# Two-layer transformer trunk with gated FFNs, three-branch mixer and cross-attention

A Trainium2 kernel in Tile, and a series of changes to it. Each change is traced through the code, then its result is given.

Each of the two layers runs a gated FFN, a mixer of sparse attention, stick-breaking attention and convolution, a cross-attention and a second FFN, each ending in a residual and layer norm. Operands are split into a float32r high and low part, and `mm3` sums three matmuls into a PSUM bank; most FFN blocks use seven quadrant products instead of eight. Weights are staged through "wst" tiles into "wh" and "wl" pairs, while activations live in the tags "A", "B", "C", "D", "T" and "G" of pool `ar`, whose slot counts stand in `NBUF`. VectorE, ScalarE and GpSimd do the elementwise work. Tile derives all semaphores from the tile accesses, and a tile's slot returns to its tag after the tile's last reader.

## The inputs

The reference program's inputs, by name, type and shape:

~~~text
x: float32 [1, 512, 1024]
mem: float32 [1, 256, 1024]
ln_g: float32 [2, 4, 1024]
ln_b: float32 [2, 4, 1024]
ffn_w_in: float32 [2, 2, 1024, 5632]
ffn_w_out: float32 [2, 2, 2816, 1024]
w_mix_in: float32 [2, 1024, 7368]
b_gate: float32 [2, 3, 1024]
kv_norm_g: float32 [2, 128]
w_uk: float32 [2, 8, 64, 128]
w_uv: float32 [2, 8, 128, 64]
conv_w: float32 [2, 3, 512]
w_branch: float32 [2, 3, 512, 1024]
w_mix_out: float32 [2, 1024, 1024]
xa_wq: float32 [2, 1024, 512]
xa_wkv: float32 [2, 1024, 1024]
xa_wo: float32 [2, 512, 1024]
rel_bias: float32 [32, 8]
~~~

## The kernel

This version passes the check below.

~~~python
import math
from contextlib import ExitStack
import concourse.bass as bass
import concourse.tile as tile
from concourse import mybir
from concourse._compat import with_exitstack
F32 = mybir.dt.float32
F32R = mybir.dt.float32r
AF = mybir.ActivationFunctionType
OP = mybir.AluOpType
AX = mybir.AxisListType
DEPTH, S, D, M = 2, 512, 1024, 256
DFF = 2816
NJ = DFF // 128
NT = S // 128
KD = D // 128
H = 8
HX = 4
EPS = 1e-5
ALPHA = (2 * DEPTH) ** 0.25
IDX_SCALE = (8 ** -0.5) * (64 ** -0.5)
TOPK = 128
FAR = 1e30
LOW = 1e38
TAKEN = -3e38
CUT = -2e38
SKEW = 384
@with_exitstack
def trunk_kernel(ctx: ExitStack, tc: tile.TileContext, x_in, xt_in, mem_in, ln_g, ln_b, ffn_in, ffn_out,
                 mix_in, b_gate, kv_g, w_u, conv_w, branch, mix_out, xa_q, xa_k, xa_v, xa_o,
                 rel_bias, onehot, out):
    nc = tc.nc
    V, A, G, PE = nc.vector, nc.scalar, nc.gpsimd, nc.tensor
    consts = ctx.enter_context(tc.tile_pool(name="consts", bufs=1))
    big = ctx.enter_context(tc.tile_pool(name="big", bufs=1))
    wp = ctx.enter_context(tc.tile_pool(name="wp", bufs=1))
    ar = ctx.enter_context(tc.tile_pool(name="ar", bufs=1))
    small = ctx.enter_context(tc.tile_pool(name="small", bufs=8))
    psum = ctx.enter_context(tc.tile_pool(name="psum", bufs=1, space=bass.MemoryType.PSUM))
    dram = ctx.enter_context(tc.tile_pool(name="dram", bufs=1, space=bass.MemoryType.DRAM))
    NBUF = {"A": 28, "B": 14, "C": 8, "D": 4, "T": 4, "G": 3}
    NBANK = {"Z": 2, "O": 2, "X": 2, "P": 2}
    def sb(tag, dt=F32, shape=(128, 512)):
        return ar.tile(list(shape), dt, name=f"a{tag}", tag=tag, bufs=NBUF[tag])
    def pair(tag, shape=(128, 512)):
        return sb(tag, F32R, shape), sb(tag, F32R, shape)
    def bank(tag, shape=(128, 512)):
        return psum.tile(list(shape), F32, name=f"p{tag}", tag=tag, bufs=NBANK[tag])
    def sm(n=1, tag="s1"):
        return small.tile([128, n], F32, name=tag, tag=tag, bufs=8 if tag in ("mx", "sums", "m8") else 4)
    def f(ap):
        return ap.bitcast(F32)
    def mm3(o, lhs, rhs, start, stop, late_rhs=False):
        lh, ll = lhs
        rh, rl = rhs
        PE.matmul(o, lh, rh, start=start, stop=False)
        if late_rhs:
            PE.matmul(o, ll, rh, start=False, stop=False)
            PE.matmul(o, lh, rl, start=False, stop=stop)
        else:
            PE.matmul(o, lh, rl, start=False, stop=False)
            PE.matmul(o, ll, rh, start=False, stop=stop)
    def split(dst, src):
        h, l = dst
        A.copy(h, src)
        V.tensor_sub(l, src, f(h))
    def cut(hl, *idx):
        return tuple(t[idx] for t in hl)
    def wst(n=1024):
        return wp.tile([128, 1152], F32, name="wst", tag="wst", bufs=3)[:, :n]
    def load_unit(src):
        st = wst()
        nc.sync.dma_start(st, src)
        return st
    def unit_pieces(src, n):
        st = wst()
        hl = [wp.tile([128, 1024], F32R, name=t, tag=t, bufs=4) for t in ("wh", "wl")]
        for i in range(n):
            c = (slice(None), slice(i * 1024 // n, (i + 1) * 1024 // n))
            nc.sync.dma_start(st[c], src[c])
            split(cut(hl, *c), st[c])
            yield hl
    def unit(src, ahead=3000):
        with tc.high_priority(offset=ahead):
            st = load_unit(src)
            h = wp.tile([128, 1024], F32R, name="wh", tag="wh", bufs=4)
            l = wp.tile([128, 1024], F32R, name="wl", tag="wl", bufs=4)
            A.copy(h, st)
            V.tensor_sub(l, st, f(h))
        return h, l
    ident = consts.tile([128, 128], F32, name="ident")
    G.memset(ident, 0.0)
    G.affine_select(out=ident, in_=ident, pattern=[[-1, 128]], compare_op=OP.not_equal, fill=1.0,
                    base=0, channel_multiplier=1)
    lowmask = consts.tile([128, 128], F32, name="lowmask")
    G.memset(lowmask, 0.0)
    G.affine_select(out=lowmask, in_=lowmask, pattern=[[-1, 128]], compare_op=OP.is_ge, fill=LOW,
                    base=0, channel_multiplier=1)
    neghalf = consts.tile([128, 4], F32, name="neghalf")
    G.memset(neghalf, -0.5)
    bg = consts.tile([128, DEPTH, 3, KD], F32, name="bg")
    nc.gpsimd.dma_start(bg, b_gate)
    G.tensor_scalar(bg, bg, 0.5, None, op0=OP.mult)
    cw = consts.tile([128, DEPTH, 3, 4], F32, name="cw")
    nc.gpsimd.dma_start(cw, conv_w)
    kvg = consts.tile([128, DEPTH, 128], F32, name="kvg")
    nc.gpsimd.dma_start(kvg, bass.AP(tensor=kv_g.tensor, offset=kv_g.offset,
                                     ap=[[0, 128], [128, DEPTH], [1, 128]]))
    X = {}
    def load_x():
        for tb in range(NT):
            for hf in range(2):
                X[tb, hf] = sb("A")
                nc.scalar.dma_start(X[tb, hf], x_in[tb * 128:(tb + 1) * 128, hf * 512:(hf + 1) * 512])
    xT = {}
    def new_xT():
        xT["h"] = big.tile([128, KD, S], F32R, name="xTh", tag="xTh")
        xT["l"] = big.tile([128, KD, S], F32R, name="xTl", tag="xTl")
    xr = {}
    def build_xT(tb, tag="X", raw=False):
        for c2 in range(2):
            p = bank(tag, (128, 4, 128))
            for i in range(4):
                PE.transpose(p[:, i, :], X[tb, c2][:, i * 128:(i + 1) * 128], ident)
            s = (slice(None), slice(4 * c2, 4 * c2 + 4), slice(tb * 128, (tb + 1) * 128))
            split((xT["h"][s], xT["l"][s]), p)
            for kp in (2 * c2, 2 * c2 + 1) if raw else ():
                if tb % 2 == 0:
                    xr[tb // 2, kp] = sb("A", shape=(128, 2, 256))
                A.copy(xr[tb // 2, kp][:, :, tb % 2 * 128:tb % 2 * 128 + 128], p[:, kp % 2 * 2:kp % 2 * 2 + 2, :])
    def proj(ps, w, t0=0, n=S):
        for k in range(KD):
            mm3(ps[:, t0:t0 + n], cut(w, slice(None), slice(k * 128, (k + 1) * 128)),
                (xT["h"][:, k, t0:t0 + n], xT["l"][:, k, t0:t0 + n]), k == 0, k == KD - 1)
    def proj_first(blocks):
        for t0 in (0, 256):
            for ps, w in blocks:
                proj(ps, w, t0, 256)
    vdr = dram.tile([H, 128, SKEW], F32, name="vdr")
    vrow = dram.tile([H, SKEW], F32, name="vrow")
    def bias_rows():
        oh = sb("T")[:32, :SKEW]
        nc.gpsimd.dma_start(oh, onehot)
        ohr = sb("T", F32R)[:32, :SKEW]
        V.tensor_copy(ohr, oh)
        rb = sb("T")[:32, :128]
        G.memset(rb, 0.0)
        nc.gpsimd.dma_start(rb[:, :H], rel_bias)
        rbs = cut(pair("G"), slice(0, 32), slice(0, 128))
        split(rbs, rb)
        p = bank("X")
        for i in range(2):
            PE.matmul(p[:, :SKEW], rbs[i], ohr, start=i == 0, stop=i == 1)
        t = sb("T")
        A.copy(t[:H, :SKEW], p[:H, :SKEW])
        far = sm(1, "far")
        V.tensor_copy(far[:H], t[:H, 0:1])
        V.tensor_scalar(t[:H, :SKEW], t[:H, :SKEW], far[:H], -1.0, op0=OP.subtract, op1=OP.mult)
        nc.gpsimd.dma_start(vrow, t[:H, :SKEW])
        nc.gpsimd.dma_start(vdr, vrow[:, None, :].to_broadcast([H, 128, SKEW]))
    def ln_load(l, i):
        gb = []
        for src in (ln_g, ln_b):
            for hf in range(2):
                t = sb("T")
                nc.scalar.dma_start(t, bass.AP(tensor=src.tensor, offset=src.offset + (l * 4 + i) * D + hf * 512,
                                               ap=[[0, 128], [1, 512]]))
                gb.append(t)
        return gb
    def resid(tb, hf, ps, coef, st):
        V.scalar_tensor_tensor(X[tb, hf], ps, coef, X[tb, hf], op0=OP.mult, op1=OP.add)
        V.bn_stats(st[:, hf, :], X[tb, hf])
    def layer_norm(tb, st, gb, final, tag="X", raw=False):
        mv = sm(2, "mv")
        V.bn_aggr(mv, st)
        rs = sm(1, "rs")
        G.tensor_scalar(rs, mv[:, 1:2], EPS / (ALPHA * ALPHA), None, op0=OP.add)
        G.tensor_tensor(rs, rs, neghalf[:, :1], op=OP.pow)
        for hf in range(2):
            c = slice(hf * 512, (hf + 1) * 512)
            V.scalar_tensor_tensor(X[tb, hf], X[tb, hf], mv[:, 0:1], gb[hf], op0=OP.subtract, op1=OP.mult)
            V.scalar_tensor_tensor(X[tb, hf], X[tb, hf], rs, gb[2 + hf], op0=OP.mult, op1=OP.add)
            if final:
                nc.scalar.dma_start(out[tb * 128:(tb + 1) * 128, c], X[tb, hf])
        if not final:
            build_xT(tb, tag, raw)
    def out_blocks(lhs, src, coef, l, i):
        nu = len(lhs) // 2
        gb = ln_load(l, i)
        new_xT()
        ws = [[unit(src(hf, u)) for u in range(nu)] for hf in range(2)]
        for tb in range(NT):
            st = small.tile([128, 2, 6], F32, name="st", tag="st", bufs=6)
            for hf in range(2):
                acc = bank("PZOX"[tb])
                for j in range(2 * nu):
                    mm3(acc, cut(lhs[j], slice(None), slice(tb * 128, (tb + 1) * 128)),
                        cut(ws[hf][j // 2], slice(None), slice(j % 2 * 512, (j % 2 + 1) * 512)),
                        j == 0, j == 2 * nu - 1)
                resid(tb, hf, acc, coef, st)
            layer_norm(tb, st, gb, False, "XPOX"[tb], True)
    def out_product(n, lhs_of, src, coef, l, i, hold, final=False, raw=False):
        lhs = []
        nu = n // 2
        sts = [small.tile([128, 2, 6], F32, name="st", tag="st", bufs=6) for _ in range(NT)]
        def step(acc, tb, u, w):
            for i2 in range(2):
                j = 2 * u + i2
                mm3(acc, cut(lhs[j], slice(None), slice(tb * 128, (tb + 1) * 128)),
                    cut(w, slice(None), slice(i2 * 512, (i2 + 1) * 512)), j == 0, j == n - 1)
        for hf in range(2):
            if hf == 1:
                gb = ln_load(l, i)
            accs = [bank("ZZOO"[tb]) for tb in range(NT)]
            held = []
            for u in range(nu):
                w = unit(src(hf, u))
                if hf == 0:
                    lhs += [lhs_of(2 * u), lhs_of(2 * u + 1)]
                if hf == 1 and u >= nu - hold:
                    held.append((u, w))
                    continue
                for tb in range(NT):
                    step(accs[tb], tb, u, w)
            if hf == 1 and not final:
                new_xT()
            for tb in range(NT):
                for u, w in held:
                    step(accs[tb], tb, u, w)
                resid(tb, hf, accs[tb], coef, sts[tb])
                if hf == 1:
                    layer_norm(tb, sts[tb], gb, final, "PXXX"[tb], raw)
    def token_sums():
        T = [[pair("B" if i < 3 or kp == 0 else "C", (128, 2, 256)) for kp in range(2)] for i in range(4)]
        t = [[sb("A", shape=(128, 2, 256)) for _ in range(2)] for _ in range(4)]
        for i in range(4):
            for kp in range(2):
                x11, x12, x21, x22 = xr[0, kp], xr[1, kp], xr[0, 2 + kp], xr[1, 2 + kp]
                if i == 0:
                    V.tensor_sub(t[0][kp], x11, x12)
                elif i == 1:
                    V.scalar_tensor_tensor(t[1][kp], t[0][kp], -1.0, x22, op0=OP.mult, op1=OP.subtract)
                elif i == 2:
                    V.tensor_sub(t[2][kp], x22, x12)
                else:
                    V.scalar_tensor_tensor(t[3][kp], t[1][kp], -1.0, x21, op0=OP.mult, op1=OP.subtract)
                split(T[i][kp], t[i][kp])
        xr.clear()
        return T
    def weight_sums(src_a, src_b):
        with tc.high_priority(offset=3000):
            lo, hi = (slice(None), slice(0, 512)), (slice(None), slice(512, 1024))
            a = load_unit(src_a)
            b = load_unit(src_b)
            b1 = b[hi]
            wa, s12, s34 = ([wp.tile([128, 1024], F32R, name=t, tag=t, bufs=4) for t in ("wh", "wl")]
                            for _ in range(3))
            split(wa, a)
            s1, s3 = sb("T"), sb("T")
            V.tensor_add(s1, b[lo], b[hi])
            V.tensor_add(s3, a[lo], b[lo])
            s2, s4 = sb("T"), sb("T")
            V.tensor_add(s2, s1, a[lo])
            split(cut(s12, *hi), s2)
            split(cut(s12, *lo), s1)
            split(cut(s34, *lo), s3)
            V.tensor_add(s4, a[hi], s2)
            split(cut(s34, *hi), s4)
            w22 = pair("D")
            split(w22, b1)
        return {"11": cut(wa, *lo), "12": cut(wa, *hi), "22": w22, "s1": cut(s12, *lo), "s2": cut(s12, *hi),
                "s3": cut(s34, *lo), "s4": cut(s34, *hi)}
    def glu(j, pa, pb, gT):
        t = sb("G")
        A.activation(t, pa, AF.Silu)
        gT.append(sb("A" if j < 20 else "C"))
        V.tensor_mul(gT[j], pb, t)
    def ffn(l, k, final=False, pre=None):
        gT = []
        first = []
        for j in range(2):
            for ab in range(2):
                first.append((bank("PZ"[j]), pre.pop(0) if pre else unit(ffn_in[l, k, j, ab])))
        T = token_sums()
        proj_first(first)
        for j in range(2):
            glu(j, first[2 * j][0], first[2 * j + 1][0], gT)
        def plain(j, tag):
            ps = []
            for ab in range(2):
                w = unit(ffn_in[l, k, j, ab])
                ps.append(bank(tag))
                proj(ps[-1], w)
            glu(j, ps[0], ps[1], gT)
        def product(o, w, rhs):
            for kb in range(4):
                mm3(o, cut(w, slice(None), slice(kb * 128, kb * 128 + 128)), rhs(kb),
                    kb == 0, kb == 3)
        def quadrant(kh, th):
            return lambda kb: tuple(xT[c][:, 4 * kh + kb, th * 256:th * 256 + 256] for c in "hl")
        def token_sum(i):
            return lambda kb: cut(T[i][kb // 2], slice(None), kb % 2, slice(None))
        plain(2, "P")
        for j in range(3, NJ - 1):
            w = weight_sums(ffn_in[l, k, j, 0], ffn_in[l, k, j, 1])
            p1, p26, p57, p34 = (bank(t, (128, 2, 256)) for t in "PXZO")
            s, t1, t2, t3 = (sb(t, shape=(128, 2, 256)) for t in "CGCG")
            product(p1[:, 0, :], w["11"], quadrant(0, 0))
            A.copy(s[:, 0, :], p1[:, 0, :])
            product(p26[:, 1, :], w["s2"], token_sum(1))
            product(p26[:, 0, :], w["12"], quadrant(1, 0))
            V.tensor_add(t1, p26, s[:, 0:1, :].to_broadcast([128, 2, 256]))
            A.activation(t1[:, 0, :], t1[:, 0, :], AF.Silu)
            product(p57[:, 0, :], w["s1"], token_sum(0))
            product(p57[:, 1, :], w["s3"], token_sum(2))
            V.tensor_add(t2, p57, t1[:, 1:2, :].to_broadcast([128, 2, 256]))
            V.tensor_add(s[:, 1, :], p57[:, 0, :], t2[:, 1, :])
            product(p34[:, 0, :], w["s4"], quadrant(1, 1))
            product(p34[:, 1, :], w["22"], token_sum(3))
            V.tensor_add(t3, p34, t2)
            A.activation(t3[:, 0, :], t3[:, 0, :], AF.Silu)
            gT.append(sb("A" if j < 20 else "C"))
            V.scalar_tensor_tensor(gT[j][:, :256], t3[:, 1, :], -1.0, t1[:, 0, :], op0=OP.mult, op1=OP.mult)
            V.scalar_tensor_tensor(gT[j][:, 256:], s[:, 1, :], -1.0, t3[:, 0, :], op0=OP.mult, op1=OP.mult)
            if l == 0 and k == 0 and j == 6:
                load_x()
        plain(NJ - 1, "X")
        if l == 0 and k == 0:
            bias_rows()
        def parts(j):
            with tc.high_priority(offset=400):
                hl = pair("B" if j < 7 else "C" if j < 10 else "D" if j < 12 else "A")
                split(hl, gT[j])
            return hl
        out_product(NJ, parts, lambda hf, u: ffn_out[l, k, hf, u], 0.5 / ALPHA, l, 3 * k, 4, final,
                    k == 1 and not final)
    xsp = dram.tile([NT, 2, 128, 512], F32, name="xsp")
    def pack_q(tag, ps, t0=0, scale=None):
        out = []
        for hp in range(2):
            t = sb(tag, F32R)
            r, o = slice(hp * 64, hp * 64 + 64), slice(64 - hp * 64, 128 - hp * 64)
            if scale is None:
                A.copy(t[r, t0:], ps[r, t0:])
                V.tensor_sub(t[o, t0:], ps[r, t0:], f(t[r, t0:]))
            else:
                A.activation(t[r, t0:], ps[r, t0:], AF.Copy, scale=scale)
                V.scalar_tensor_tensor(t[o, t0:], ps[r, t0:], scale, f(t[r, t0:]), op0=OP.mult, op1=OP.subtract)
            out.append(t)
        return out
    def pack_k(pk):
        kd = [sb("B", F32R) for _ in range(2)]
        kl = []
        for hp in range(2):
            r = slice(hp * 64, hp * 64 + 64)
            for o in (hp, 1 - hp):
                A.copy(kd[hp][o * 64:o * 64 + 64, :], pk[r, :])
            kl.append(low_rows("B", pk, kd[hp], hp))
        return kd, kl
    def pack_v(pv):
        vr = sb("G")
        A.copy(vr, pv)
        pt = bank("X", (128, 4, 128))
        for b in range(4):
            PE.transpose(pt[:, b, :], vr[:, b * 128:(b + 1) * 128], ident)
        vt = []
        for hp in range(2):
            t = sb("B", F32R, (128, 4, 128))
            r, o = slice(hp * 64, hp * 64 + 64), slice(64 - hp * 64, 128 - hp * 64)
            A.copy(t[:, :, r], pt[:, :, r])
            V.tensor_sub(t[:, :, o], pt[:, :, r], f(t[:, :, r]))
            vt.append(t)
        return vt
    def head_values(vt, y, hp, P, tag):
        r, o = slice(hp * 64, hp * 64 + 64), slice(64 - hp * 64, 128 - hp * 64)
        po = bank("O")
        pT = transposed(P, 0)
        for kb in range(4):
            cur, pT = pT, transposed(P, kb + 1) if kb < 3 else None
            for i in range(2):
                PE.matmul(po[:, kb * 128:], vt[hp][:, kb, :], cur[i], start=kb == 0 and i == 0,
                          stop=kb == 3 and i == 1)
        t = sb(tag)
        A.copy(t[r, :], po[o, :])
        V.tensor_add(t[r, :], po[r, :], t[r, :])
        split(cut(y, r, slice(None)), t[r, :])
    def low_rows(tag, src, high, hp):
        t = sb(tag, F32R)
        r, o = slice(hp * 64, hp * 64 + 64), slice(64 - hp * 64, 128 - hp * 64)
        G.memset(f(t[o, :]), 0.0)
        V.tensor_sub(t[r, :], src[r, :], f(high[r, :]))
        return t
    def dot64(o, q, kd, kl, c0, W):
        PE.matmul(o, q[:, c0:c0 + 128], kd[:, :W], start=True, stop=False)
        PE.matmul(o, q[:, c0:c0 + 128], kl[:, :W], start=False, stop=True)
    def transposed(P, kb):
        n = (4 - kb) * 128
        pt = bank("X")
        for qb in range(kb, 4):
            PE.transpose(pt[:, (qb - kb) * 128:(qb - kb + 1) * 128], P[qb][:, kb * 128:(kb + 1) * 128], ident)
        pT = pair("D")
        split(cut(pT, slice(None), slice(0, n)), pt[:, :n])
        return cut(pT, slice(None), slice(0, n))
    def mixer(l):
        for tb in range(NT):
            for hf in range(2):
                nc.scalar.dma_start(xsp[tb, hf], X[tb, hf])
                del X[tb, hf]
        def block(i, t0=0):
            w = unit(mix_in[l, i])
            ps = bank("P")
            proj(ps, w, t0, S - t0)
            return ps
        first = [(bank(t), unit(mix_in[l, i])) for t, i in (("P", 0), ("P", 1), ("Z", 6), ("Z", 7))]
        proj_first(first)
        yc, ya, yb, acc = [], [], [], {}
        def conv_in(pcc, pch):
            c = sb("G")
            A.copy(c, pcc)
            z = small.tile([128, S + 4], F32, name="zc", tag="zc", bufs=1)
            G.memset(z[:, :2], 0.0)
            V.tensor_mul(z[:, 2:S + 2], pch, c)
            return z
        def conv(j):
            z = z0 if j == 0 else conv_in(block(6 + 3 * j), block(7 + 3 * j))
            y = sb("G")
            A.activation(y, z[:, 2:S + 2], AF.Copy, scale=cw[:, l, 2, j:j + 1])
            V.scalar_tensor_tensor(y, z[:, 1:S + 1], cw[:, l, 1, j:j + 1], y, op0=OP.mult, op1=OP.add)
            V.scalar_tensor_tensor(y, z[:, 0:S], cw[:, l, 0, j:j + 1], y, op0=OP.mult, op1=OP.add)
            pcb = block(8 + 3 * j)
            V.tensor_mul(y, pcb, y)
            yc.append(pair("A"))
            split(yc[j], y)
        z0 = conv_in(first[2][0], first[3][0])
        raw = sb("T")
        A.copy(raw, first[0][0])
        pt = bank("X", (128, 4, 128))
        for b in range(4):
            PE.transpose(pt[:, b, :], raw[:, b * 128:(b + 1) * 128], ident)
        cn = sb("T", shape=(128, 4, 128))
        ss = sm(4, "ss")
        for b in range(4):
            A.activation(cn[:, b, :], pt[:, b, :], AF.Square, accum_out=ss[:, b:b + 1])
        rk = sm(4, "rk")
        G.tensor_scalar(rk, ss, 1.0 / 128, EPS, op0=OP.mult, op1=OP.add)
        G.tensor_tensor(rk, rk, neghalf, op=OP.pow)
        for b in range(4):
            V.scalar_tensor_tensor(cn[:, b, :], pt[:, b, :], rk[:, b:b + 1], kvg[:, l, :], op0=OP.mult,
                                   op1=OP.mult)
        pt = bank("X")
        for b in range(4):
            PE.transpose(pt[:, b * 128:(b + 1) * 128], cn[:, b, :], ident)
        ckT = pair("A")
        split(ckT, pt)
        pik = first[1][0]
        raw = sb("T")
        A.copy(raw, pik)
        ikd, ikl = pair("D")
        for o in (0, 64):
            s = (slice(o, o + 64), slice(None))
            A.copy(ikd[s], pik[0:64, :])
            V.tensor_sub(ikl[s], pik[0:64, :], f(ikd[s]))
        pt = bank("X", (128, 4, 128))
        for b in range(4):
            PE.transpose(pt[:, b, :], raw[:, b * 128:(b + 1) * 128], ident)
        iw = small.tile([128, 4, 8], F32, name="iw", tag="iw", bufs=2)
        A.activation(iw, pt[:, :, 64:72], AF.Copy, scale=IDX_SCALE)
        scores = wst(1152)
        sc = {1: scores[:, 0:256], 2: scores[:, 256:640], 3: scores[:, 640:1152]}
        for p in range(4):
            iq = pack_q("B", block(2 + p, 128), 128)
            for hp in range(2):
                h = 2 * p + hp
                for qb in (1, 2, 3):
                    W = (qb + 1) * 128
                    z = bank("Z")
                    dot64(z[:, :W], iq[hp], ikd, ikl, qb * 128, W)
                    r = sb("T")
                    A.activation(r[:, :W], z[:, :W], AF.Relu)
                    wcol = iw[:, qb, h:h + 1]
                    if h == 0:
                        V.tensor_scalar(sc[qb][:, :W], r[:, :W], wcol, None, op0=OP.mult)
                    else:
                        V.scalar_tensor_tensor(sc[qb][:, :W], r[:, :W], wcol, sc[qb][:, :W],
                                               op0=OP.mult, op1=OP.add)
        for qb in (1, 2, 3):
            d = slice(qb * 128, (qb + 1) * 128)
            V.tensor_sub(sc[qb][:, d], sc[qb][:, d], lowmask)
        def topk_rounds(r0, r1):
            for r in range(r0, r1):
                for qb in (1, 2, 3):
                    W = (qb + 1) * 128
                    m8 = sm(8, "m8")
                    V.max(m8, sc[qb][:, :W])
                    V.match_replace(out=sc[qb][:, :W], in_to_replace=m8, in_values=sc[qb][:, :W],
                                    imm_value=TAKEN)
                    if r == TOPK // 8 - 1:
                        V.tensor_scalar(sc[qb][:, :W], sc[qb][:, :W], CUT, FAR, op0=OP.is_gt, op1=OP.mult)
        def sb_proj(p):
            q = pack_q("B", block(18 + 3 * p))
            kd, kl = pack_k(block(19 + 3 * p))
            vt = pack_v(block(20 + 3 * p))
            yb.append(pair("A"))
            return q, kd, kl, vt
        def sb_weights(pr, hp):
            q, kd, kl, vt = pr
            P = []
            for qb in range(4):
                W = (qb + 1) * 128
                d = slice(qb * 128, W)
                z = bank("Z")
                dot64(z[:, :W], q[hp], kd[hp], kl[hp], qb * 128, W)
                m = sb("T")
                A.activation(m[:, :W], z[:, :W], AF.Sigmoid, scale=-0.125)
                s = sb("C")
                A.activation(s[:, :W], z[:, :W], AF.Sigmoid, scale=0.125)
                for t, fill in ((m, 1.0), (s, 0.0)):
                    G.affine_select(out=t[:, d], in_=t[:, d], pattern=[[-1, 128]], compare_op=OP.is_gt,
                                    fill=fill, base=0, channel_multiplier=1)
                mr = m[:, :W][:, ::-1]
                V.tensor_tensor_scan(mr, mr, mr, 1.0, op0=OP.mult, op1=OP.bypass)
                ins = V.tensor_mul(s[:, :W - 1], s[:, :W - 1], m[:, 1:W])
                P.append(s)
            return P, ins
        def open_gate(b, j, tag="G"):
            pg = block(34 + 8 * b + j)
            g = sb(tag)
            A.activation(g, pg, AF.Tanh, scale=0.5, bias=bg[:, l, b, j:j + 1])
            return g
        def gate(b, j, ys, w, i, g=None):
            g = g or open_gate(b, j)
            pb = bank("P")
            for k in range(4):
                mm3(pb, cut(w, slice(None), slice(i * 512 + k * 128, i * 512 + (k + 1) * 128)), ys[k],
                    k == 0, k == 3)
            if j in acc:
                V.scalar_tensor_tensor(g, g, 1.0, pb, op0=OP.add, op1=OP.mult)
                V.tensor_add(acc[j], acc[j], g)
            else:
                acc[j] = sb("A")
                V.scalar_tensor_tensor(acc[j], g, 1.0, pb, op0=OP.add, op1=OP.mult)
        def gates(b, jp, ys, early={}):
            w = unit(branch[l, jp, b])
            for i in range(2):
                gate(b, 2 * jp + i, ys, w, i, early.get(2 * jp + i))
        pend = None
        for st in range(8):
            p, hp = divmod(st, 2)
            if hp == 0:
                pr = sb_proj(p)
            P, ins = sb_weights(pr, hp)
            if st < 4:
                conv(st)
            else:
                gates(2, st - 4, yc)
            if pend:
                head_values(*pend)
            pend = (pr[3], yb[p], hp, P, "T")
            with tc.issue_after(ins.ins):
                topk_rounds(2 * st, 2 * st + 2)
        head_values(*pend)
        w_st = load_unit(w_u[l])
        pt = bank("X")
        for p in range(4):
            PE.transpose(pt[:, p * 128:(p + 1) * 128], w_st[:, p * 128:(p + 1) * 128], ident)
        wuk, wuv = pair("B"), pair("A")
        split(wuk, pt)
        split(wuv, w_st[:, 512:])
        def expand(w, p):
            ps = bank("Z")
            mm3(ps, cut(w, slice(None), slice(p * 128, (p + 1) * 128)), ckT, True, True)
            return ps
        def dsa_proj(p):
            q = pack_q("B", block(30 + p), 0, -0.125)
            kd, kl = pack_k(expand(wuk, p))
            return q, kd, kl, pack_v(expand(wuv, p))
        def dsa_weights(pr, p, hp):
            h = 2 * p + hp
            q, kd, kl, vt = pr
            toep = small.tile([128, 256], F32, name="toep", tag="toep", bufs=2)
            nc.scalar.dma_start(toep, bass.AP(tensor=vdr.tensor, offset=vdr.offset + h * 128 * SKEW + 128,
                                              ap=[[SKEW - 1, 128], [1, 256]]))
            P = []
            for qb in range(4):
                W = (qb + 1) * 128
                z = bank("Z")
                dot64(z[:, :W], q[hp], kd[hp], kl[hp], qb * 128, W)
                n0 = max(W - 256, 0)
                V.tensor_add(z[:, n0:W], z[:, n0:W], toep[:, 256 - (W - n0):])
                e = sb("C")
                mx = sm(1, "mx")
                V.tensor_tensor_reduce(out=e[:, :W], in0=z[:, :W], in1=sc[qb][:, :W] if qb else lowmask,
                                       scale=1.0, scalar=3e38, op0=OP.add, op1=OP.min, accum_out=mx)
                sums = sm(1, "sums")
                A.activation(e[:, :W], e[:, :W], AF.Exp, scale=-1.0, bias=mx, accum_out=sums)
                V.reciprocal(sums, sums)
                V.tensor_scalar(e[:, :W], e[:, :W], sums, None, op0=OP.mult)
                P.append(e)
            return P
        pend = None
        for st in range(8):
            p, hp = divmod(st, 2)
            if hp == 0:
                pr = dsa_proj(p)
                ya.append(pair("A"))
            P = dsa_weights(pr, p, hp)
            if hp == 0:
                gw = unit(branch[l, p, 1])
            gate(1, st, yb, gw, hp)
            if pend:
                head_values(*pend)
            pend = (pr[3], ya[p], hp, P, "D")
        early = {j: open_gate(0, j, "T") for j in range(4)}
        mT = memory_load()
        head_values(*pend)
        kT = memory_keys(l, mT)
        mg = []
        for jp in range(4):
            gates(0, jp, ya, early)
            for j in (2 * jp, 2 * jp + 1):
                mg.append(pair("B" if j < 7 else "C"))
                split(mg[j], acc[j])
        for tb in range(NT):
            for hf in range(2):
                X[tb, hf] = sb("A")
                nc.scalar.dma_start(X[tb, hf], xsp[tb, hf])
        out_product(len(mg), mg.__getitem__, lambda hf, u: mix_out[l, hf, u], 0.5 / ALPHA, l, 1, 4)
        return kT, mT
    def memory_load():
        mT = [pair("A", (128, 2, M)) for _ in range(4)]
        for i in range(4):
            t = sb("C", shape=(128, 2, M))
            nc.scalar.dma_start(t, mem_in[i])
            split(mT[i], t)
        return mT
    def memory_keys(l, mT):
        kT = [pair("A", (128, 2, M)) for _ in range(2)]
        for h in range(HX):
            w = unit(xa_k[l, h])
            ps = bank("Z")
            for k in range(KD):
                mm3(ps[:, :M], cut(w, slice(None), slice(k * 128, (k + 1) * 128)),
                    cut(mT[k // 2], slice(None), k % 2, slice(None)), k == 0, k == KD - 1)
            split(cut(kT[h // 2], slice(None), h % 2, slice(None)), ps[:, :M])
        return kT
    def memory_values(l, mT, between):
        vs = [pair("A") for _ in range(2)]
        ps = [bank("P") for _ in range(2)]
        ws = [unit(xa_v[l, u]) for u in range(4)]
        for mb in range(2):
            for k in range(KD):
                mm3(ps[mb], cut(mT[k // 2], slice(None), k % 2, slice(mb * 128, (mb + 1) * 128)),
                    cut(ws[k // 2], slice(None), slice(k % 2 * 512, (k % 2 + 1) * 512)), k == 0, k == KD - 1)
            split(vs[mb], ps[mb])
            between(mb)
        return vs
    def cross(l, kT, mT):
        scale = 128 ** -0.5
        first = [(bank("P" if h < 2 else "Z"), unit(xa_q[l, h])) for h in range(HX)]
        q = [pair("B") for _ in range(HX)]
        oT = []
        def queries(t):
            c = (slice(None), slice(t * 256, t * 256 + 256))
            for h in range(HX):
                proj(*first[h], t * 256, 256)
            for h in range(HX):
                split(cut(q[h], *c), first[h][0][c])
        def weights(t, h):
            e = sb("C", shape=(128, 2, M))
            z = bank("O", (128, 2, M))
            for i in range(2):
                qb = 2 * t + i
                mm3(z[:, i, :], cut(q[h], slice(None), slice(qb * 128, (qb + 1) * 128)),
                    cut(kT[h // 2], slice(None), h % 2, slice(None)), True, True)
            mx = sm(2, "mx")
            V.tensor_reduce(mx, z, axis=AX.X, op=OP.max)
            V.tensor_scalar(mx, mx, -scale, None, op0=OP.mult)
            sums = sm(2, "sums")
            for i in range(2):
                A.activation(e[:, i, :], z[:, i, :], AF.Exp, scale=scale, bias=mx[:, i:i + 1],
                             accum_out=sums[:, i:i + 1])
            V.reciprocal(sums, sums)
            for i in range(2):
                V.tensor_scalar(e[:, i, :], e[:, i, :], sums[:, i:i + 1], None, op0=OP.mult)
            return e
        def turned(e):
            pt = bank("X", (128, 2, 256))
            for mb in range(2):
                for i in range(2):
                    PE.transpose(pt[:, mb, i * 128:(i + 1) * 128], e[:, i, mb * 128:(mb + 1) * 128], ident)
            pT = pair("D", (128, 2, 256))
            split(pT, pt)
            return pT
        def values(t, h, pT):
            o = bank("O")
            for mb in range(2):
                mm3(o[:, :256], cut(vs[mb], slice(None), slice(h * 128, (h + 1) * 128)),
                    cut(pT, slice(None), mb, slice(None)), mb == 0, mb == 1, True)
            split(cut(oT[h], slice(None), slice(t * 256, t * 256 + 256)), o[:, :256])
        queries(0)
        e = {(0, h): weights(0, h) for h in range(HX)}
        queries(1)
        e.update({(1, h): weights(1, h) for h in range(HX)})
        order = [(t, h) for t in range(2) for h in range(HX)]
        pT = {}
        def turn(n):
            if n < len(order):
                pT[n] = turned(e[order[n]])
        vs = memory_values(l, mT, lambda mb: turn(mb))
        oT += [pair("A") for _ in range(HX)]
        for n, (t, h) in enumerate(order):
            values(t, h, pT[n])
            turn(n + 2)
        out_blocks(oT, lambda hf, u: xa_o[l, hf, u], 1.0 / ALPHA, l, 2)
    new_xT()
    with tc.high_priority(offset=8000):
        head = unit_pieces(ffn_in[0, 0, 0, 0], 2)
        for n in range(8):
            if n in (0, 2):
                w0 = next(head)
            t = xr[n // 4, n % 4] = sb("A", shape=(128, 2, 256))
            nc.sync.dma_start(t, xt_in[n // 4, n % 4])
            s = (slice(None), slice(2 * (n % 4), 2 * (n % 4) + 2), slice(n // 4 * 256, n // 4 * 256 + 256))
            split((xT["h"][s], xT["l"][s]), t)
            if n == 3:
                w1 = unit(ffn_in[0, 0, 0, 1], 0)
    pre = [w0, w1]
    for l in range(DEPTH):
        ffn(l, 0, pre=pre)
        cross(l, *mixer(l))
        ffn(l, 1, final=l == DEPTH - 1)
def _layout(inp):
    import numpy as np
    a = {k: np.asarray(v) for k, v in inp.items()}
    L = DEPTH
    c = np.ascontiguousarray
    def cols(w):
        n = w.shape[-1] // 128
        return w.reshape(L, KD, 128, n, 128).transpose(0, 3, 2, 1, 4).reshape(L, n, 128, 1024)
    def rows(w):
        n = w.shape[1] // 256
        return w.reshape(L, n, 2, 128, 2, 512).transpose(0, 4, 1, 3, 2, 5).reshape(L, 2, n, 128, 1024)
    w = a["ffn_w_in"].reshape(L, 2, KD, 128, 2, NJ, 128)
    ffn_in = w.transpose(0, 1, 5, 4, 3, 2, 6).reshape(L, 2, NJ, 2, 128, 1024)
    ffn_out = a["ffn_w_out"].reshape(L, 2, NJ // 2, 2, 128, 2, 512).transpose(0, 1, 5, 2, 4, 3, 6)
    ffn_out = ffn_out.reshape(L, 2, 2, NJ // 2, 128, 1024)
    o = np.cumsum([0, 512, 128, 512, 64, 8, 512, 512, 512, 512, 512, 512, 1024, 1024, 1024])
    qa, ckv, iq, ik, iw, qs, ks, vs, cb, cc, ch, ga, gb, gc = [
        a["w_mix_in"][:, :, o[i]:o[i + 1]] for i in range(14)]
    def b(t, j):
        return t[:, :, j * 128:(j + 1) * 128]
    pad = np.zeros((L, D, 56), np.float32)
    parts = [ckv, ik, iw, pad, iq]
    parts += [b(t, j) for j in range(4) for t in (cc, ch, cb)]
    parts += [b(t, j) for j in range(4) for t in (qs, ks, vs)]
    parts += [qa, ga, gb, gc]
    mix_in = cols(np.concatenate(parts, axis=-1))
    br = a["w_branch"].reshape(L, 3, 4, 128, 4, 2, 128).transpose(0, 4, 1, 3, 5, 2, 6)
    br = br.reshape(L, 4, 3, 128, 1024)
    wuk = a["w_uk"].reshape(L, 4, 128, 128).transpose(0, 2, 1, 3).reshape(L, 128, 512)
    wuv = a["w_uv"].transpose(0, 2, 1, 3).reshape(L, 128, 512)
    xk, xv = a["xa_wkv"][:, :, :512], a["xa_wkv"][:, :, 512:]
    xv = xv.reshape(L, 4, 2, 128, 512).transpose(0, 1, 3, 2, 4).reshape(L, 4, 128, 1024)
    idx = 256 - np.arange(SKEW)
    n = np.maximum(idx, 0)
    nf = np.maximum(n, 1).astype(np.float32)
    large = 16 + (np.log(nf / np.float32(16)) / np.float32(math.log(8.0)) * np.float32(16)).astype(np.int32)
    bucket = np.where(n < 16, n, np.minimum(large, 31))
    onehot = ((np.arange(32)[:, None] == bucket[None, :]) & (idx >= 0)[None, :]).astype(np.float32)
    return {k: c(v) for k, v in {
        "x": a["x"].reshape(S, D), "xt": a["x"].reshape(2, 256, 4, 2, 128).transpose(0, 2, 4, 3, 1),
        "mem": a["mem"].reshape(M, 4, 2, 128).transpose(1, 3, 2, 0), "ln_g": a["ln_g"], "ln_b": a["ln_b"],
        "ffn_in": ffn_in, "ffn_out": ffn_out, "mix_in": mix_in,
        "b_gate": a["b_gate"].reshape(L, 3, KD, 128).transpose(3, 0, 1, 2),
        "kv_g": a["kv_norm_g"], "w_u": np.concatenate([wuk, wuv], axis=-1),
        "conv_w": a["conv_w"].reshape(L, 3, 4, 128).transpose(3, 0, 1, 2),
        "branch": br, "mix_out": rows(a["w_mix_out"]), "xa_q": cols(a["xa_wq"]), "xa_k": cols(xk),
        "xa_v": xv, "xa_o": rows(a["xa_wo"]), "rel_bias": a["rel_bias"], "onehot": onehot}.items()}
def kernel(**inputs):
    import concourse.bacc as _bacc
    import concourse.tile as _tile
    from concourse import mybir as _mybir
    from concourse.bass_utils import run_bass_kernel_spmd as _run
    nc = _bacc.Bacc("TRN2", target_bir_lowering=False, num_devices=1)
    arrays, args = {}, []
    for name, v in _layout(inputs).items():
        arrays[f"in_{name}"] = v
        args.append(nc.dram_tensor(f"in_{name}", v.shape, _mybir.dt.from_np(v.dtype), kind="ExternalInput").ap())
    args.append(nc.dram_tensor("out_x", (S, D), F32, kind="ExternalOutput").ap())
    with _tile.TileContext(nc, schedule_with_timeline_sim=True) as tc:
        trunk_kernel(tc, *args)
    r = _run(nc, [arrays], core_ids=[0])
    return r.results[0]["out_x"].reshape(1, S, D)
~~~

## The check

Each version is built for the chip and then run in the instruction-level simulator with its race detector on. The run must end, and the outputs must be finite and agree with the reference within bounds. A version can fail by a data race (a PSUM bank conflict among them), a semaphore race, a deadlock, NaN or inf, wrong values, a read of memory that it has not written, or a refusal by the build. The simulator fills memory that was never written with NaN and refuses most reads of bytes that still belong to an earlier tile. Tile gives a tile its slot at its first write; tiles of one tag take their slots in the order in which the code first writes them, while other ready work may be reordered; a deadlock over slots is found when the kernel is built.

## Change 1, to the kernel above

~~~diff
--- before.py
+++ after.py
@@ -38,7 +38,7 @@
     small = ctx.enter_context(tc.tile_pool(name="small", bufs=8))
     psum = ctx.enter_context(tc.tile_pool(name="psum", bufs=1, space=bass.MemoryType.PSUM))
     dram = ctx.enter_context(tc.tile_pool(name="dram", bufs=1, space=bass.MemoryType.DRAM))
-    NBUF = {"A": 28, "B": 14, "C": 8, "D": 4, "T": 4, "G": 3}
+    NBUF = {"A": 28, "B": 12, "C": 8, "D": 6, "T": 4, "G": 3}
     NBANK = {"Z": 2, "O": 2, "X": 2, "P": 2}
     def sb(tag, dt=F32, shape=(128, 512)):
         return ar.tile(list(shape), dt, name=f"a{tag}", tag=tag, bufs=NBUF[tag])
@@ -231,7 +231,7 @@
                 if hf == 1:
                     layer_norm(tb, sts[tb], gb, final, "PXXX"[tb], raw)
     def token_sums():
-        T = [[pair("B" if i < 3 or kp == 0 else "C", (128, 2, 256)) for kp in range(2)] for i in range(4)]
+        T = [[pair("B" if i < 3 else "CD"[kp], (128, 2, 256)) for kp in range(2)] for i in range(4)]
         t = [[sb("A", shape=(128, 2, 256)) for _ in range(2)] for _ in range(4)]
         for i in range(4):
             for kp in range(2):
@@ -329,7 +329,7 @@
             bias_rows()
         def parts(j):
             with tc.high_priority(offset=400):
-                hl = pair("B" if j < 7 else "C" if j < 10 else "D" if j < 12 else "A")
+                hl = pair("B" if j < 6 else "C" if j < 9 else "D" if j < 12 else "A")
                 split(hl, gT[j])
             return hl
         out_product(NJ, parts, lambda hf, u: ffn_out[l, k, hf, u], 0.5 / ALPHA, l, 3 * k, 4, final,
@@ -371,14 +371,12 @@
             V.tensor_sub(t[:, :, o], pt[:, :, r], f(t[:, :, r]))
             vt.append(t)
         return vt
-    def head_values(vt, y, hp, P, tag):
+    def head_values(vt, y, hp, pT, tag):
         r, o = slice(hp * 64, hp * 64 + 64), slice(64 - hp * 64, 128 - hp * 64)
         po = bank("O")
-        pT = transposed(P, 0)
         for kb in range(4):
-            cur, pT = pT, transposed(P, kb + 1) if kb < 3 else None
             for i in range(2):
-                PE.matmul(po[:, kb * 128:], vt[hp][:, kb, :], cur[i], start=kb == 0 and i == 0,
+                PE.matmul(po[:, kb * 128:], vt[hp][:, kb, :], pT[kb][i], start=kb == 0 and i == 0,
                           stop=kb == 3 and i == 1)
         t = sb(tag)
         A.copy(t[r, :], po[o, :])
@@ -393,14 +391,21 @@
     def dot64(o, q, kd, kl, c0, W):
         PE.matmul(o, q[:, c0:c0 + 128], kd[:, :W], start=True, stop=False)
         PE.matmul(o, q[:, c0:c0 + 128], kl[:, :W], start=False, stop=True)
-    def transposed(P, kb):
-        n = (4 - kb) * 128
-        pt = bank("X")
-        for qb in range(kb, 4):
-            PE.transpose(pt[:, (qb - kb) * 128:(qb - kb + 1) * 128], P[qb][:, kb * 128:(kb + 1) * 128], ident)
-        pT = pair("D")
-        split(cut(pT, slice(None), slice(0, n)), pt[:, :n])
-        return cut(pT, slice(None), slice(0, n))
+    def transposed(P):
+        out = {}
+        for group in ((0,), (1, 3), (2,)):
+            pt = bank("X")
+            n = 0
+            for kb in group:
+                out[kb] = slice(n, n + (4 - kb) * 128)
+                for qb in range(kb, 4):
+                    PE.transpose(pt[:, n:n + 128], P[qb][:, kb * 128:(kb + 1) * 128], ident)
+                    n += 128
+            pT = pair("D")
+            split(cut(pT, slice(None), slice(0, n)), pt[:, :n])
+            for kb in group:
+                out[kb] = cut(pT, slice(None), out[kb])
+        return out
     def mixer(l):
         for tb in range(NT):
             for hf in range(2):
@@ -549,16 +554,16 @@
             if hp == 0:
                 pr = sb_proj(p)
             P, ins = sb_weights(pr, hp)
+            pT = transposed(pend[3]) if pend else None
             if st < 4:
                 conv(st)
             else:
                 gates(2, st - 4, yc)
             if pend:
-                head_values(*pend)
+                head_values(*pend[:3], pT, pend[4])
             pend = (pr[3], yb[p], hp, P, "T")
             with tc.issue_after(ins.ins):
                 topk_rounds(2 * st, 2 * st + 2)
-        head_values(*pend)
         w_st = load_unit(w_u[l])
         pt = bank("X")
         for p in range(4):
@@ -597,22 +602,27 @@
                 V.tensor_scalar(e[:, :W], e[:, :W], sums, None, op0=OP.mult)
                 P.append(e)
             return P
-        pend = None
         for st in range(8):
             p, hp = divmod(st, 2)
+            if st == 0:
+                pT = transposed(pend[3])
             if hp == 0:
                 pr = dsa_proj(p)
                 ya.append(pair("A"))
+            if st == 0:
+                head_values(*pend[:3], pT, pend[4])
             P = dsa_weights(pr, p, hp)
+            pT = transposed(pend[3]) if st else None
             if hp == 0:
                 gw = unit(branch[l, p, 1])
             gate(1, st, yb, gw, hp)
-            if pend:
-                head_values(*pend)
-            pend = (pr[3], ya[p], hp, P, "D")
+            if st:
+                head_values(*pend[:3], pT, pend[4])
+            pend = (pr[3], ya[p], hp, P, "G")
+        pT = transposed(pend[3])
         early = {j: open_gate(0, j, "T") for j in range(4)}
         mT = memory_load()
-        head_values(*pend)
+        head_values(*pend[:3], pT, pend[4])
         kT = memory_keys(l, mT)
         mg = []
         for jp in range(4):
~~~

The change moves two slots from tag "B" to tag "D", retags token_sums and parts, makes transposed build all of a head's transposes in three pairs before head_values, and runs the last stick-breaking head inside the DSA loop. Two things are to be checked: whether wuk, dsa_proj's tiles and the pending vt fit tag "B" together, and whether the mg pairs held for out_product fit their tags' slots.

`wuk` takes two "B" slots. `dsa_proj` takes eight: two in `pack_q`, two `kd` and two `kl` in `pack_k`, two in `pack_v`. The pending `vt` holds one more, `vt[1]`, until a `head_values` call that follows `dsa_proj`. The preceding q, `kd` and `kl` have their last `dot64` earlier in the code. The sum 2 + 8 + 1 = 11 fits the twelve slots.

`mg.append(pair("B" if j < 7 else "C"))` asks for seven "B" pairs, 14 tiles. `mg[0]` to `mg[5]` fill all 12 slots and `mg[6]` waits. Their last readers are the `step` calls of the hf == 1 pass in `out_product`.

That pass needs four banks from `accs = [bank("ZZOO"[tb]) for tb in range(NT)]`, and the hf == 0 accumulators hold both "Z" and both "O" banks. `resid` frees those after u == 3, which reads `lhs[6]`, the unwritten `mg[6]`. So `mg[6]` waits for "B" slots, those slots for the hf == 1 steps, the steps for banks, and the banks for `mg[6]`. The circle is closed, and the build finds a deadlock.

Verdict: it deadlocks.

Result: the version deadlocked.

~~~text
DeadlockException: Deadlock detected!
Tile zc_18225 (needed by I-18226, InstMemset from kernel.py::426) is waiting for a slot of tag 'zc' (without tag= or offset=, a tile's tag is its name) of pool 'small' (bufs=1); all of that tag's slots are held by zc_17505.
Tile toep_20388 (needed by I-20389, InstDMACopy from kernel.py::586) is waiting for a slot of tag 'toep' (without tag= or offset=, a tile's tag is its name) of pool 'small' (bufs=2); all of that tag's slots are held by toep_20083, toep_20183.
Tile aT_9581 (needed by I-9582, InstDMACopy from kernel.py::166) is waiting for a slot of tag 'T' of pool 'ar' (bufs=4); all of that tag's slots are held by aT_8733, aT_8735, aT_8737, aT_8739.
[cut]
~~~

## Change 2, to the kernel above

~~~diff
--- before.py
+++ after.py
@@ -38,7 +38,7 @@
     small = ctx.enter_context(tc.tile_pool(name="small", bufs=8))
     psum = ctx.enter_context(tc.tile_pool(name="psum", bufs=1, space=bass.MemoryType.PSUM))
     dram = ctx.enter_context(tc.tile_pool(name="dram", bufs=1, space=bass.MemoryType.DRAM))
-    NBUF = {"A": 28, "B": 14, "C": 8, "D": 4, "T": 4, "G": 3}
+    NBUF = {"A": 28, "B": 12, "C": 8, "D": 6, "T": 4, "G": 3}
     NBANK = {"Z": 2, "O": 2, "X": 2, "P": 2}
     def sb(tag, dt=F32, shape=(128, 512)):
         return ar.tile(list(shape), dt, name=f"a{tag}", tag=tag, bufs=NBUF[tag])
@@ -231,7 +231,7 @@
                 if hf == 1:
                     layer_norm(tb, sts[tb], gb, final, "PXXX"[tb], raw)
     def token_sums():
-        T = [[pair("B" if i < 3 or kp == 0 else "C", (128, 2, 256)) for kp in range(2)] for i in range(4)]
+        T = [[pair("B" if i < 3 else "CD"[kp], (128, 2, 256)) for kp in range(2)] for i in range(4)]
         t = [[sb("A", shape=(128, 2, 256)) for _ in range(2)] for _ in range(4)]
         for i in range(4):
             for kp in range(2):
@@ -329,7 +329,7 @@
             bias_rows()
         def parts(j):
             with tc.high_priority(offset=400):
-                hl = pair("B" if j < 7 else "C" if j < 10 else "D" if j < 12 else "A")
+                hl = pair("B" if j < 6 else "C" if j < 9 else "D" if j < 12 else "A")
                 split(hl, gT[j])
             return hl
         out_product(NJ, parts, lambda hf, u: ffn_out[l, k, hf, u], 0.5 / ALPHA, l, 3 * k, 4, final,
@@ -371,14 +371,12 @@
             V.tensor_sub(t[:, :, o], pt[:, :, r], f(t[:, :, r]))
             vt.append(t)
         return vt
-    def head_values(vt, y, hp, P, tag):
+    def head_values(vt, y, hp, pT, tag):
         r, o = slice(hp * 64, hp * 64 + 64), slice(64 - hp * 64, 128 - hp * 64)
         po = bank("O")
-        pT = transposed(P, 0)
         for kb in range(4):
-            cur, pT = pT, transposed(P, kb + 1) if kb < 3 else None
             for i in range(2):
-                PE.matmul(po[:, kb * 128:], vt[hp][:, kb, :], cur[i], start=kb == 0 and i == 0,
+                PE.matmul(po[:, kb * 128:], vt[hp][:, kb, :], pT[kb][i], start=kb == 0 and i == 0,
                           stop=kb == 3 and i == 1)
         t = sb(tag)
         A.copy(t[r, :], po[o, :])
@@ -393,14 +391,21 @@
     def dot64(o, q, kd, kl, c0, W):
         PE.matmul(o, q[:, c0:c0 + 128], kd[:, :W], start=True, stop=False)
         PE.matmul(o, q[:, c0:c0 + 128], kl[:, :W], start=False, stop=True)
-    def transposed(P, kb):
-        n = (4 - kb) * 128
-        pt = bank("X")
-        for qb in range(kb, 4):
-            PE.transpose(pt[:, (qb - kb) * 128:(qb - kb + 1) * 128], P[qb][:, kb * 128:(kb + 1) * 128], ident)
-        pT = pair("D")
-        split(cut(pT, slice(None), slice(0, n)), pt[:, :n])
-        return cut(pT, slice(None), slice(0, n))
+    def transposed(P):
+        out = {}
+        for group in ((0,), (1, 3), (2,)):
+            pt = bank("X")
+            n = 0
+            for kb in group:
+                out[kb] = slice(n, n + (4 - kb) * 128)
+                for qb in range(kb, 4):
+                    PE.transpose(pt[:, n:n + 128], P[qb][:, kb * 128:(kb + 1) * 128], ident)
+                    n += 128
+            pT = pair("D")
+            split(cut(pT, slice(None), slice(0, n)), pt[:, :n])
+            for kb in group:
+                out[kb] = cut(pT, slice(None), out[kb])
+        return out
     def mixer(l):
         for tb in range(NT):
             for hf in range(2):
@@ -549,16 +554,16 @@
             if hp == 0:
                 pr = sb_proj(p)
             P, ins = sb_weights(pr, hp)
+            pT = transposed(pend[3]) if pend else None
             if st < 4:
                 conv(st)
             else:
                 gates(2, st - 4, yc)
             if pend:
-                head_values(*pend)
+                head_values(*pend[:3], pT, pend[4])
             pend = (pr[3], yb[p], hp, P, "T")
             with tc.issue_after(ins.ins):
                 topk_rounds(2 * st, 2 * st + 2)
-        head_values(*pend)
         w_st = load_unit(w_u[l])
         pt = bank("X")
         for p in range(4):
@@ -597,9 +602,10 @@
                 V.tensor_scalar(e[:, :W], e[:, :W], sums, None, op0=OP.mult)
                 P.append(e)
             return P
-        pend = None
         for st in range(8):
             p, hp = divmod(st, 2)
+            if st == 0:
+                pT = transposed(pend[3])
             if hp == 0:
                 pr = dsa_proj(p)
                 ya.append(pair("A"))
@@ -607,18 +613,19 @@
             if hp == 0:
                 gw = unit(branch[l, p, 1])
             gate(1, st, yb, gw, hp)
-            if pend:
-                head_values(*pend)
-            pend = (pr[3], ya[p], hp, P, "D")
+            if st:
+                head_values(*pend[:3], pT, pend[4])
+            pend = (pr[3], ya[p], hp, P, "G")
+        pT = transposed(pend[3])
         early = {j: open_gate(0, j, "T") for j in range(4)}
         mT = memory_load()
-        head_values(*pend)
+        head_values(*pend[:3], pT, pend[4])
         kT = memory_keys(l, mT)
         mg = []
         for jp in range(4):
             gates(0, jp, ya, early)
             for j in (2 * jp, 2 * jp + 1):
-                mg.append(pair("B" if j < 7 else "C"))
+                mg.append(pair("B" if j < 6 else "C"))
                 split(mg[j], acc[j])
         for tb in range(NT):
             for hf in range(2):
~~~

The change shifts two slots from tag "B" to "D", retags token_sums, parts and mg, and has transposed produce a head's transposes as pT, which head_values now takes as an argument. Two things are to be checked: whether each DSA-loop head_values call receives the pT made from its own pend[3], and whether both row halves of yb[3] are written before gate reads them.

In the DSA loop `pT = transposed(pend[3])` stands only under `if st == 0:`, where `pend` is the last stick-breaking entry. No line in the loop rebuilds `pT`, while `pend` is replaced on every pass. The seven `head_values` calls at st 1 to 7 therefore combine DSA values with stick-breaking weights. Those bytes are written, so this fault gives wrong values that only the output comparison catches.

`head_values` writes only rows `r` of `y`. The call at st == 7 of the stick-breaking loop writes rows 0–63 of `yb[3]` and that pass leaves `pend` holding `yb[3]` with hp = 1. At DSA st == 0, `if st:` skips the call, and `pend = (pr[3], ya[p], hp, P, "G")` drops that entry. Rows 64–127 of `yb[3]` are never written.

`gate(1, st, yb, gw, hp)` at st == 0 passes `ys[3]` to `mm3` with all 128 rows. The tile is an "A" tile, and the first FFN's 20 `gT` and 8 `X` tiles had already used all 28 slots. The unwritten rows still belong to an earlier tile, so this read is refused before any output is compared.

Verdict: it reads memory that it has not written, or goes out of bounds.

Result: the version read memory that it had not written, or went out of bounds.

~~~text
RuntimeError: Attempt to read data for sbuf tensor aA_6124 (id: 903) accessed memory that's potentially conflicting with
  - aA_1020 (line 44, id: 150)
~~~

## Change 3, to the kernel above

~~~diff
--- before.py
+++ after.py
@@ -66,10 +66,12 @@
         V.tensor_sub(l, src, f(h))
     def cut(hl, *idx):
         return tuple(t[idx] for t in hl)
-    def wst(n=1024):
-        return wp.tile([128, 1152], F32, name="wst", tag="wst", bufs=3)[:, :n]
-    def load_unit(src):
-        st = wst()
+    def wst():
+        return wp.tile([128, 1024], F32, name="wst", tag="wst", bufs=2)
+    def score_tile():
+        return big.tile([128, 1152], F32, name="scores", tag="scores")
+    def load_unit(src, spare=False):
+        st = score_tile()[:, :1024] if spare else wst()
         nc.sync.dma_start(st, src)
         return st
     def unit_pieces(src, n):
@@ -247,11 +249,11 @@
                 split(T[i][kp], t[i][kp])
         xr.clear()
         return T
-    def weight_sums(src_a, src_b):
+    def weight_sums(src_a, src_b, n):
         with tc.high_priority(offset=3000):
             lo, hi = (slice(None), slice(0, 512)), (slice(None), slice(512, 1024))
-            a = load_unit(src_a)
-            b = load_unit(src_b)
+            a = load_unit(src_a, 2 * n % 3 == 2)
+            b = load_unit(src_b, (2 * n + 1) % 3 == 2)
             b1 = b[hi]
             wa, s12, s34 = ([wp.tile([128, 1024], F32R, name=t, tag=t, bufs=4) for t in ("wh", "wl")]
                             for _ in range(3))
@@ -302,7 +304,7 @@
             return lambda kb: cut(T[i][kb // 2], slice(None), kb % 2, slice(None))
         plain(2, "P")
         for j in range(3, NJ - 1):
-            w = weight_sums(ffn_in[l, k, j, 0], ffn_in[l, k, j, 1])
+            w = weight_sums(ffn_in[l, k, j, 0], ffn_in[l, k, j, 1], j)
             p1, p26, p57, p34 = (bank(t, (128, 2, 256)) for t in "PXZO")
             s, t1, t2, t3 = (sb(t, shape=(128, 2, 256)) for t in "CGCG")
             product(p1[:, 0, :], w["11"], quadrant(0, 0))
@@ -465,7 +467,7 @@
             PE.transpose(pt[:, b, :], raw[:, b * 128:(b + 1) * 128], ident)
         iw = small.tile([128, 4, 8], F32, name="iw", tag="iw", bufs=2)
         A.activation(iw, pt[:, :, 64:72], AF.Copy, scale=IDX_SCALE)
-        scores = wst(1152)
+        scores = score_tile()
         sc = {1: scores[:, 0:256], 2: scores[:, 256:640], 3: scores[:, 640:1152]}
         for p in range(4):
             iq = pack_q("B", block(2 + p, 128), 128)
~~~

The change cuts wst to two 1024-column buffers and gives the index scores their own single-buffer tile in big, which weight_sums also uses for every third staging load. Two things are to be checked: whether the one "scores" slot passes between sc and the weight_sums loads only after its last reader, and whether two wst slots cover all staging tiles held at once.

In `ffn(l, 0)` the last "scores" load is b for n = 20, since 41 % 3 is 2. Its readers are the sums and `split` calls of that same `weight_sums`, ahead of the mixer in code. `sc` is first written at h == 0 and last read by `V.tensor_tensor_reduce` at DSA st 7. The tag's next tile is a for n = 4 in `ffn(l, 1)`, since 8 % 3 is 2. First writes follow code order, so `tc.high_priority(offset=3000)` cannot put that load ahead of `sc`, and no reader of `sc` needs it. The widths 256 + 384 + 512 fill the 1152 columns.

`unit` holds one "wst" tile until its copy and subtraction. `weight_sums` holds two when n % 3 is 0, and otherwise one plus "scores". At the start `unit_pieces` holds one and `w1` the second; `w_st` holds one. The readers in `weight_sums` write three of four "wh" and "wl" slots, four "T" tiles and two of four "D" tiles. Earlier blocks' splits and products release these without any later staging tile. Two slots cover every load.

Verdict: it passes the check.

Result: the version passed the check.

## Change 4, to the kernel above

~~~diff
--- before.py
+++ after.py
@@ -38,7 +38,7 @@
     small = ctx.enter_context(tc.tile_pool(name="small", bufs=8))
     psum = ctx.enter_context(tc.tile_pool(name="psum", bufs=1, space=bass.MemoryType.PSUM))
     dram = ctx.enter_context(tc.tile_pool(name="dram", bufs=1, space=bass.MemoryType.DRAM))
-    NBUF = {"A": 28, "B": 14, "C": 8, "D": 4, "T": 4, "G": 3}
+    NBUF = {"A": 28, "B": 12, "C": 8, "D": 6, "T": 4, "G": 3}
     NBANK = {"Z": 2, "O": 2, "X": 2, "P": 2}
     def sb(tag, dt=F32, shape=(128, 512)):
         return ar.tile(list(shape), dt, name=f"a{tag}", tag=tag, bufs=NBUF[tag])
@@ -231,7 +231,7 @@
                 if hf == 1:
                     layer_norm(tb, sts[tb], gb, final, "PXXX"[tb], raw)
     def token_sums():
-        T = [[pair("B" if i < 3 or kp == 0 else "C", (128, 2, 256)) for kp in range(2)] for i in range(4)]
+        T = [[pair("B" if i < 3 else "CD"[kp], (128, 2, 256)) for kp in range(2)] for i in range(4)]
         t = [[sb("A", shape=(128, 2, 256)) for _ in range(2)] for _ in range(4)]
         for i in range(4):
             for kp in range(2):
@@ -329,7 +329,7 @@
             bias_rows()
         def parts(j):
             with tc.high_priority(offset=400):
-                hl = pair("B" if j < 7 else "C" if j < 10 else "D" if j < 12 else "A")
+                hl = pair("B" if j < 6 else "C" if j < 9 else "D" if j < 12 else "A")
                 split(hl, gT[j])
             return hl
         out_product(NJ, parts, lambda hf, u: ffn_out[l, k, hf, u], 0.5 / ALPHA, l, 3 * k, 4, final,
@@ -371,14 +371,12 @@
             V.tensor_sub(t[:, :, o], pt[:, :, r], f(t[:, :, r]))
             vt.append(t)
         return vt
-    def head_values(vt, y, hp, P, tag):
+    def head_values(vt, y, hp, pT, tag):
         r, o = slice(hp * 64, hp * 64 + 64), slice(64 - hp * 64, 128 - hp * 64)
         po = bank("O")
-        pT = transposed(P, 0)
         for kb in range(4):
-            cur, pT = pT, transposed(P, kb + 1) if kb < 3 else None
             for i in range(2):
-                PE.matmul(po[:, kb * 128:], vt[hp][:, kb, :], cur[i], start=kb == 0 and i == 0,
+                PE.matmul(po[:, kb * 128:], vt[hp][:, kb, :], pT[kb][i], start=kb == 0 and i == 0,
                           stop=kb == 3 and i == 1)
         t = sb(tag)
         A.copy(t[r, :], po[o, :])
@@ -393,14 +391,21 @@
     def dot64(o, q, kd, kl, c0, W):
         PE.matmul(o, q[:, c0:c0 + 128], kd[:, :W], start=True, stop=False)
         PE.matmul(o, q[:, c0:c0 + 128], kl[:, :W], start=False, stop=True)
-    def transposed(P, kb):
-        n = (4 - kb) * 128
-        pt = bank("X")
-        for qb in range(kb, 4):
-            PE.transpose(pt[:, (qb - kb) * 128:(qb - kb + 1) * 128], P[qb][:, kb * 128:(kb + 1) * 128], ident)
-        pT = pair("D")
-        split(cut(pT, slice(None), slice(0, n)), pt[:, :n])
-        return cut(pT, slice(None), slice(0, n))
+    def transposed(P):
+        out = {}
+        for group in ((0,), (1, 3), (2,)):
+            pt = bank("X")
+            n = 0
+            for kb in group:
+                out[kb] = slice(n, n + (4 - kb) * 128)
+                for qb in range(kb, 4):
+                    PE.transpose(pt[:, n:n + 128], P[qb][:, kb * 128:(kb + 1) * 128], ident)
+                    n += 128
+            pT = pair("D")
+            split(cut(pT, slice(None), slice(0, n)), pt[:, :n])
+            for kb in group:
+                out[kb] = cut(pT, slice(None), out[kb])
+        return out
     def mixer(l):
         for tb in range(NT):
             for hf in range(2):
@@ -549,16 +554,16 @@
             if hp == 0:
                 pr = sb_proj(p)
             P, ins = sb_weights(pr, hp)
+            pT = transposed(pend[3]) if pend else None
             if st < 4:
                 conv(st)
             else:
                 gates(2, st - 4, yc)
             if pend:
-                head_values(*pend)
+                head_values(*pend[:3], pT, pend[4])
             pend = (pr[3], yb[p], hp, P, "T")
             with tc.issue_after(ins.ins):
                 topk_rounds(2 * st, 2 * st + 2)
-        head_values(*pend)
         w_st = load_unit(w_u[l])
         pt = bank("X")
         for p in range(4):
@@ -597,28 +602,33 @@
                 V.tensor_scalar(e[:, :W], e[:, :W], sums, None, op0=OP.mult)
                 P.append(e)
             return P
-        pend = None
         for st in range(8):
             p, hp = divmod(st, 2)
+            if st == 0:
+                pT = transposed(pend[3])
             if hp == 0:
                 pr = dsa_proj(p)
                 ya.append(pair("A"))
+            if st == 0:
+                head_values(*pend[:3], pT, pend[4])
             P = dsa_weights(pr, p, hp)
+            pT = transposed(pend[3]) if st else None
             if hp == 0:
                 gw = unit(branch[l, p, 1])
             gate(1, st, yb, gw, hp)
-            if pend:
-                head_values(*pend)
-            pend = (pr[3], ya[p], hp, P, "D")
+            if st:
+                head_values(*pend[:3], pT, pend[4])
+            pend = (pr[3], ya[p], hp, P, "G")
+        pT = transposed(pend[3])
         early = {j: open_gate(0, j, "T") for j in range(4)}
         mT = memory_load()
-        head_values(*pend)
+        head_values(*pend[:3], pT, pend[4])
         kT = memory_keys(l, mT)
         mg = []
         for jp in range(4):
             gates(0, jp, ya, early)
             for j in (2 * jp, 2 * jp + 1):
-                mg.append(pair("B" if j < 7 else "C"))
+                mg.append(pair("B" if j < 6 else "C"))
                 split(mg[j], acc[j])
         for tb in range(NT):
             for hf in range(2):
~~~

The change moves two slots from tag "B" to "D", retags token_sums, parts and mg, builds each head's transposes in three pairs ahead of head_values, and finishes the last stick-breaking head inside the DSA loop. Two things are to be checked: whether wuk, dsa_proj's tiles and the pending vt fit tag "B" together, and whether each head_values call gets the pT of its own pend.

`wuk` takes two "B" slots and `dsa_proj` eight: two for q, two `kd`, two `kl`, two `vt`. The pending `vt` of the head before holds one, `vt[1]`, until its `head_values`, which follows `dsa_proj` both at st == 0 and at st 2, 4 and 6. The older q, `kd` and `kl` have their last `dot64` earlier in code. The sum is 11 of 12. The retagged lists fit too: `token_sums`, `parts` and `mg` each take six "B" pairs, 12 tiles. In "C" three `parts` pairs beside `gT[20]` and `gT[21]` make eight, and in "D" three `parts` pairs make six.

Both loops replace `pend` only after `head_values`. In the stick-breaking loop, `pT = transposed(pend[3]) if pend else None` precedes that call within the same pass. At DSA st == 0 both lines use the last stick-breaking `pend`, so rows 64–127 of `yb[3]` are written before `gate`. At st 1 to 7 and after the loop, `transposed(pend[3])` again precedes the call on an unchanged `pend`. Each `transposed` fills three pairs, the six "D" slots, and `head_values` reads them before the next one. Its groups are 512, 384 + 128 and 256 columns wide, at most one bank each.

Verdict: it passes the check.

Result: the version passed the check.

## Change 5, on top of change 4

~~~diff
--- before.py
+++ after.py
@@ -231,7 +231,7 @@
                 if hf == 1:
                     layer_norm(tb, sts[tb], gb, final, "PXXX"[tb], raw)
     def token_sums():
-        T = [[pair("B" if i < 3 else "CD"[kp], (128, 2, 256)) for kp in range(2)] for i in range(4)]
+        T = [[pair("B" if i < 3 or kp == 0 else "C", (128, 2, 256)) for kp in range(2)] for i in range(4)]
         t = [[sb("A", shape=(128, 2, 256)) for _ in range(2)] for _ in range(4)]
         for i in range(4):
             for kp in range(2):
~~~

The change returns the token_sums pair for i == 3, kp == 0 to tag "B" and the pair for kp == 1 to tag "C", leaving NBUF as it is. Two things are to be checked: whether all the T pairs that stay live through the product loop fit the twelve "B" slots, and whether tag "C" holds its T pair beside s, t2 and the late gT tiles.

The condition `i < 3 or kp == 0` is true for seven of the eight pairs, so `T` asks tag "B" for 14 tiles. `NBUF` gives "B" 12 slots. `T[0]`, `T[1]` and `T[2]` fill them, and `T[3][0]` waits. Every pass from j = 3 to j = 20 reads `token_sum(1)`, `token_sum(0)` and `token_sum(2)`, so no slot returns before j = 20.

At j = 3, `product(p34[:, 1, :], w["22"], token_sum(3))` reads `T[3][0]`, so `V.tensor_add(t3, p34, t2)` waits. First writes within tag "G" follow code order, so `t1` of j = 4 comes after `t3` of j = 3 and waits as well. `p26` of j = 4 then keeps one "X" bank, and j = 5 takes the other. `p26` of j = 6 has no bank, and j = 20 is never reached: `T[3][0]` waits for itself.

Tag "C" is not short: one `T` pair, `s`, `t2`, `gT[20]` and `gT[21]` make six of eight slots. The "B" count alone deadlocks the build.

Verdict: it deadlocks.

Result: the version deadlocked.

~~~text
DeadlockException: Deadlock detected!
Tile zc_4819 (needed by I-4820, InstMemset from kernel.py::426) is waiting for a slot of tag 'zc' (without tag= or offset=, a tile's tag is its name) of pool 'small' (bufs=1); all of that tag's slots are held by zc_4099.
Tile aB_174 (needed by I-205, InstTensorCopy from kernel.py::65) is waiting for a slot of tag 'B' of pool 'ar' (bufs=12); all of that tag's slots are held by aB_162, aB_163, aB_164, aB_165, aB_166, aB_167, aB_168, aB_169, aB_170, aB_171, aB_172, aB_173.
Tile aD_906 (needed by I-908, InstTensorCopy from kernel.py::65) is waiting for a slot of tag 'D' of pool 'ar' (bufs=6); all of that tag's slots are held by aD_504, aD_505, aD_638, aD_639, aD_772, aD_773.
[cut]
~~~
